# Rotary position embedding of a float32 [8, 2048, 16, 64] tensor

A Trainium2 kernel in Tile, and a series of changes to it. Each change is traced through the code, then its result is given.

The kernel gives each of 128 partitions 16 consecutive sequence rows of a batch and loads the 8 batches as float16 tiles through casting DMAs on the gpsimd queue, with five slots in `rope_io`. In batch 0 the first two rows of each partition take another way: a float32 load into `head` on the sync queue and a scalar-engine copy into the tile. `rotate` runs three vector operations: the swapped halves times the signed sine into `v`, the tile times the cosine in place, and their sum in place. Results go out by casting gpsimd stores, except that the last two rows of each partition in batch 7 are staged as float32 in `head` and leave on the sync queue. Tile derives the semaphores from reads and writes, and manual dependencies fix the order of the first loads and of the final stores.

## The reference

~~~python
import numpy as np
def setup_inputs():
    batch, seq_len, num_heads, head_dim = (8, 2048, 16, 64)
    return {'x': np.random.randn(batch, seq_len, num_heads, head_dim).astype(np.float32), 'cos': np.random.randn(seq_len, head_dim // 2).astype(np.float32), 'sin': np.random.randn(seq_len, head_dim // 2).astype(np.float32)}
def reference(x: np.ndarray, cos: np.ndarray, sin: np.ndarray) -> np.ndarray:
    head_dim = x.shape[-1]
    x1 = x[..., :head_dim // 2].copy()
    x2 = x[..., head_dim // 2:].copy()
    cos = cos[None, :, None, :].copy()
    sin = sin[None, :, None, :].copy()
    out1 = x1 * cos - x2 * sin
    out2 = x1 * sin + x2 * cos
    return np.concatenate([out1, out2], axis=-1).astype(np.float32)
import numpy as _np_drawn
_drawn = setup_inputs
def setup_inputs():
    _np_drawn.random.seed(165775339)
    return _drawn()
~~~

## The kernel

This version passes the check below.

~~~python
from contextlib import ExitStack
import concourse.bass as bass
import concourse.tile as tile
from concourse import bass_utils, mybir
from concourse._compat import with_exitstack
@with_exitstack
def kernel_body(
    ctx: ExitStack,
    tc: tile.TileContext,
    x: bass.AP,
    cos: bass.AP,
    sin: bass.AP,
    out: bass.AP,
):
    nc = tc.nc
    f16 = mybir.dt.float16
    f32 = mybir.dt.float32
    B, S, H, D = x.shape
    Dh = D // 2
    P = nc.NUM_PARTITIONS
    J = S // P
    NBUF = 5
    const_pool = ctx.enter_context(tc.tile_pool(name="rope_const", bufs=1))
    io_pool = ctx.enter_context(tc.tile_pool(name="rope_io", bufs=NBUF))
    tmp_pool = ctx.enter_context(tc.tile_pool(name="rope_tmp", bufs=1))
    JA = 2
    head = const_pool.tile([P, JA, H, D], f32)
    x0 = x[0].rearrange("(p j) h d -> p j (h d)", j=J)
    sin_f = const_pool.tile([P, J, Dh], f32)
    cos_f = const_pool.tile([P, J, Dh], f32)
    cos_h = const_pool.tile([P, J, Dh], f16)
    sin_h = const_pool.tile([P, J, D], f16)
    nc.sync.dma_start(out=sin_f, in_=sin.rearrange("(p j) d -> p j d", j=J))
    nc.sync.dma_start(
        out=head.rearrange("p j h d -> p (j h d)"),
        in_=x0[:, 0:JA, :].rearrange("p j f -> p (j f)"),
    )
    nc.sync.dma_start(out=cos_f, in_=cos.rearrange("(p j) d -> p j d", j=J))
    loads = []
    def load(b):
        xt = io_pool.tile([P, J, H, D], f16)
        j0 = JA if b == 0 else 0
        dma = nc.gpsimd.dma_start(
            out=xt[:, j0:J, :, :].rearrange("p j h d -> p (j h d)"),
            in_=x[b].rearrange("(p j) h d -> p j (h d)", j=J)[:, j0:J, :].rearrange("p j f -> p (j f)"),
        )
        loads.append(dma)
        return xt
    def store(b, xt, j0=0):
        return nc.gpsimd.dma_start(
            out=out[b].rearrange("(p j) h d -> p j (h d)", j=J)[:, j0:J, :].rearrange("p j f -> p (j f)"),
            in_=xt[:, j0:J, :, :].rearrange("p j h d -> p (j h d)"),
        )
    def rotate(xt, j0, j1):
        v = tmp_pool.tile([P, J, H, D], f16)
        n = j1 - j0
        js = slice(j0, j1)
        shape = [P, n, H, 2, Dh]
        sin_b = sin_h[:, js, :].rearrange("p j (e d) -> p j e d", e=2).unsqueeze(2).to_broadcast(shape)
        cos_b = cos_h[:, js, :].unsqueeze(2).to_broadcast([P, n, 2 * H, Dh])
        xe = xt[:, js, :, :].rearrange("p j h (e d) -> p j h e d", e=2)
        nc.vector.tensor_mul(
            out=v[:, js, :, :].rearrange("p j h (e d) -> p j h e d", e=2),
            in0=xe[:, :, :, ::-1, :],
            in1=sin_b,
        )
        xw = xt[:, js, :, :].rearrange("p j h (e d) -> p j (h e) d", d=Dh)
        nc.vector.tensor_mul(out=xw, in0=xw, in1=cos_b)
        xa = xt[:, js, :, :].rearrange("p j h d -> p (j h d)")
        nc.vector.tensor_add(out=xa, in0=xa, in1=v[:, js, :, :].rearrange("p j h d -> p (j h d)"))
    tiles = [load(0)]
    tiles.append(load(1))
    nc.scalar.copy(
        out=tiles[0][:, 0:JA, :, :].rearrange("p j h d -> p (j h d)"),
        in_=head.rearrange("p j h d -> p (j h d)"),
    )
    nc.scalar.copy(out=sin_h[:, :, Dh:D], in_=sin_f)
    nc.scalar.mul(out=sin_h[:, :, 0:Dh], in_=sin_f, mul=-1.0)
    nc.scalar.copy(out=cos_h, in_=cos_f)
    rotate(tiles[0], 0, JA)
    def part(b, j0, j1):
        return (
            out[b].rearrange("(p j) h d -> p j (h d)", j=J)[:, j0:j1, :].rearrange("p j f -> p (j f)"),
            tiles[b][:, j0:j1, :, :].rearrange("p j h d -> p (j h d)"),
        )
    ring = [loads[0], loads[1]]
    for b in range(2, NBUF):
        tiles.append(load(b))
        ring.append(loads[b])
    for a, b in zip(ring[1:], ring[:-1]):
        tc.add_manual_dep(
            a.ins,
            b.ins.name,
            mybir.DependencyInfo(mybir.DependencyClass.NoSync, mybir.DependencyReason.DATA),
            reason="order of the ring",
        )
    for b in range(B):
        rotate(tiles[b], JA if b == 0 else 0, J)
        if b < B - 1:
            store(b, tiles[b])
        if b + NBUF < B:
            tiles.append(load(b + NBUF))
    dst, src = part(B - 1, 0, 9)
    gate = nc.gpsimd.dma_start(out=dst, in_=src)
    dst, src = part(B - 1, 9, J - JA)
    rest = nc.gpsimd.dma_start(out=dst, in_=src)
    tc.add_manual_dep(
        rest.ins,
        gate.ins.name,
        mybir.DependencyInfo(mybir.DependencyClass.NoSync, mybir.DependencyReason.DATA),
        reason="order of the ring",
    )
    dst, src = part(B - 1, J - JA, J)
    nc.scalar.copy(out=head.rearrange("p j h d -> p (j h d)"), in_=src)
    end = nc.sync.dma_start(out=dst, in_=head.rearrange("p j h d -> p (j h d)"))
    tc.add_manual_dep(
        end.ins,
        gate.ins.name,
        mybir.DependencyInfo(mybir.DependencyClass.Sync, mybir.DependencyReason.DATA),
        reason="the last rows go out behind this part",
    )
_INS = ['x', 'cos', 'sin']
_OUTS = [((8, 2048, 16, 64), 'float32')]
def kernel(**inputs):
    import numpy as _np
    import concourse.bacc as _bacc
    import concourse.tile as _tile
    from concourse import mybir as _mybir
    from concourse.bass_utils import run_bass_kernel_spmd as _run
    nc = _bacc.Bacc("TRN2", target_bir_lowering=False, num_devices=1)
    arrays, args = {}, []
    for name in _INS:
        a = _np.ascontiguousarray(inputs[name])
        if a.dtype.kind in "iu":
            a = a.astype(_np.int64)
        arrays[f"in_{name}_dram"] = a
        args.append(nc.dram_tensor(f"in_{name}_dram", a.shape, _mybir.dt.from_np(a.dtype), kind="ExternalInput").ap())
    for i, (shape, dtype) in enumerate(_OUTS):
        dt = _mybir.dt.from_np(_np.dtype(dtype))
        args.append(nc.dram_tensor(f"out_{i}_dram", shape, dt, kind="ExternalOutput").ap())
    with _tile.TileContext(nc) as tc:
        kernel_body(tc, *args)
    r = _run(nc, [arrays], core_ids=[0])
    got = tuple(r.results[0][f"out_{i}_dram"] for i in range(len(_OUTS)))
    return got[0]
~~~

## The check

Each version is built for the chip and then run in the instruction-level simulator with its race detector on. The run must end, and the outputs must be finite and agree with the reference within bounds. A version can fail by a data race (a PSUM bank conflict among them), a semaphore race, a deadlock, NaN or inf, wrong values, a read of memory that it has not written, or a refusal by the build. The simulator fills memory that was never written with NaN and refuses most reads of bytes that still belong to an earlier tile. Tile gives a tile its slot at its first write; tiles of one tag take their slots in the order in which the code first writes them, while other ready work may be reordered; a deadlock over slots is found when the kernel is built.

## Change 1, to the kernel above

~~~diff
--- before.py
+++ after.py
@@ -97,7 +97,7 @@
     for b in range(B):
         rotate(tiles[b], JA if b == 0 else 0, J)
         if b < B - 1:
-            store(b, tiles[b])
+            store(b, tiles[b], 1 if b == 0 else 0)
         if b + NBUF < B:
             tiles.append(load(b + NBUF))
     dst, src = part(B - 1, 0, 9)
~~~

The store of batch 0 now starts at row 1 of each partition's `J` rows instead of row 0, while the stores of the other batches keep their ranges. Two things are to be checked: whether every row of `out[0]`, row 0 included, is written by some DMA, and whether rows 1 to `J` of `tiles[0]` are fully rotated when `store` reads them.

For `b == 0` the call is `store(b, tiles[b], 1 if b == 0 else 0)`, so `j0` is 1 and the destination slice `[:, j0:J, :]` covers rows 1 to 15 of the `J` = 16 rows that each partition owns. The other writers of `out` are the same call for `b` = 1 to 6 and the three DMAs built from `part(B - 1, ...)`, which all go to batch 7. No line names row 0 of `out[0]`, so sequence positions 0, 16, ..., 2032 of batch 0 have no writer.

Rows 0 and 1 of `tiles[0]` are rotated by `rotate(tiles[0], 0, JA)`, and rows 2 to 15 by the loop's `rotate` with `j0` = `JA`. Both stand before `store`, and Tile makes its read wait for those vector writes. Rows 1 to 15 therefore leave rotated, while the finished row 0 stays in SBUF.

The 128 missing rows, of 16 × 64 = 1024 elements each, keep what the output memory held: NaN in the simulator, arbitrary old data on a chip.

Verdict: it produces NaN or inf.

Result: the version produced NaN or inf.

~~~text
output 0 (8, 2048, 16, 64): relative error nan (under 2e-2 is asked for); farthest at (0, 0, 0, 0): nan for 0.16637498140335083; 131072 of 16777216 elements are not finite
~~~

## Change 2, to the kernel above

~~~diff
--- before.py
+++ after.py
@@ -69,6 +69,11 @@
         xa = xt[:, js, :, :].rearrange("p j h d -> p (j h d)")
         nc.vector.tensor_add(out=xa, in0=xa, in1=v[:, js, :, :].rearrange("p j h d -> p (j h d)"))
     tiles = [load(0)]
+    opening = nc.gpsimd.dma_start(
+        out=out[0].rearrange("(p j) h d -> p j (h d)", j=J)[0:P, 0, 0:1],
+        in_=nc.const_aps.tensor(0.0, [P, 1], f32),
+        allow_slow_non_contiguous=True,
+    )
     tiles.append(load(1))
     nc.scalar.copy(
         out=tiles[0][:, 0:JA, :, :].rearrange("p j h d -> p (j h d)"),
@@ -83,7 +88,17 @@
             out[b].rearrange("(p j) h d -> p j (h d)", j=J)[:, j0:j1, :].rearrange("p j f -> p (j f)"),
             tiles[b][:, j0:j1, :, :].rearrange("p j h d -> p (j h d)"),
         )
-    ring = [loads[0], loads[1]]
+    row = const_pool.tile([P, H * D], f32)
+    dst, src = part(0, 0, 1)
+    nc.scalar.copy(out=row, in_=src)
+    first = nc.sync.dma_start(out=dst, in_=row)
+    tc.add_manual_dep(
+        first.ins,
+        opening.ins.name,
+        mybir.DependencyInfo(mybir.DependencyClass.Sync, mybir.DependencyReason.DATA),
+        reason="the result replaces the zeros",
+    )
+    ring = [loads[0], opening, loads[1]]
     for b in range(2, NBUF):
         tiles.append(load(b))
         ring.append(loads[b])
@@ -97,7 +112,7 @@
     for b in range(B):
         rotate(tiles[b], JA if b == 0 else 0, J)
         if b < B - 1:
-            store(b, tiles[b])
+            store(b, tiles[b], 1 if b == 0 else 0)
         if b + NBUF < B:
             tiles.append(load(b + NBUF))
     dst, src = part(B - 1, 0, 9)
~~~

A small `opening` DMA writes zeros into row 0 of `out[0]`, the rotated row 0 then goes out through a new tile `row` on the sync queue, and the batch 0 store starts at row 1. Two things are to be checked: whether `first` lands after `opening` where they overlap, and whether `row` and `store` together cover all of `out[0]` with rotated values.

`opening` writes one element of row 0 in each partition, and `first` writes the whole row. The manual dependency between them has class `DependencyClass.Sync`, so `first` waits for the completion of `opening`. `first` carries row 0 after `rotate(tiles[0], 0, JA)`, and `store` with `j0` = 1 carries rows 1 to 15. Order and coverage both hold.

What decides is the memory for `row = const_pool.tile([P, H * D], f32)`. It has its own tag and takes 1024 × 4 bytes = 4 KiB per partition. `const_pool` already holds `head` at 8 KiB, `sin_f` and `cos_f` at 2 KiB each, `cos_h` at 1 KiB and `sin_h` at 2 KiB, so it grows from 15 to 19 KiB. `rope_io` needs 5 × 32 = 160 KiB.

The Trainium skill, "SBUF — State Buffer", gives about 208 KiB usable per partition, after 16 KiB of descriptor scratch. The first two pools leave about 29 KiB, while the single `v` tile of `rope_tmp` needs 16 × 1024 × 2 bytes = 32 KiB. The pool cannot be placed, and nothing runs.

Verdict: the build refuses it.

Result: the version was refused by the build.

~~~text
ValueError: Not enough space for pool "rope_tmp" with 32 kb per partition, max_allocated=0 in MemoryType.SB. There was 28.84375 kb per partition left
  Pool allocated at kernel.py:25
  line 157, in kernel: kernel_body(tc, *args)
~~~

## Change 3, to the kernel above

~~~diff
--- before.py
+++ after.py
@@ -24,25 +24,19 @@
     io_pool = ctx.enter_context(tc.tile_pool(name="rope_io", bufs=NBUF))
     tmp_pool = ctx.enter_context(tc.tile_pool(name="rope_tmp", bufs=1))
     JA = 2
-    head = const_pool.tile([P, JA, H, D], f32)
-    x0 = x[0].rearrange("(p j) h d -> p j (h d)", j=J)
+    tail = const_pool.tile([P, JA, H, D], f32)
     sin_f = const_pool.tile([P, J, Dh], f32)
     cos_f = const_pool.tile([P, J, Dh], f32)
     cos_h = const_pool.tile([P, J, Dh], f16)
     sin_h = const_pool.tile([P, J, D], f16)
     nc.sync.dma_start(out=sin_f, in_=sin.rearrange("(p j) d -> p j d", j=J))
-    nc.sync.dma_start(
-        out=head.rearrange("p j h d -> p (j h d)"),
-        in_=x0[:, 0:JA, :].rearrange("p j f -> p (j f)"),
-    )
     nc.sync.dma_start(out=cos_f, in_=cos.rearrange("(p j) d -> p j d", j=J))
     loads = []
     def load(b):
         xt = io_pool.tile([P, J, H, D], f16)
-        j0 = JA if b == 0 else 0
         dma = nc.gpsimd.dma_start(
-            out=xt[:, j0:J, :, :].rearrange("p j h d -> p (j h d)"),
-            in_=x[b].rearrange("(p j) h d -> p j (h d)", j=J)[:, j0:J, :].rearrange("p j f -> p (j f)"),
+            out=xt.rearrange("p j h d -> p (j h d)"),
+            in_=x[b].rearrange("(p j) h d -> p (j h d)", j=J),
         )
         loads.append(dma)
         return xt
@@ -69,11 +63,12 @@
         xa = xt[:, js, :, :].rearrange("p j h d -> p (j h d)")
         nc.vector.tensor_add(out=xa, in0=xa, in1=v[:, js, :, :].rearrange("p j h d -> p (j h d)"))
     tiles = [load(0)]
+    opening = nc.gpsimd.dma_start(
+        out=out[0].rearrange("(p j) h d -> p j (h d)", j=J)[0:P, 0, 0:1],
+        in_=nc.const_aps.tensor(0.0, [P, 1], f32),
+        allow_slow_non_contiguous=True,
+    )
     tiles.append(load(1))
-    nc.scalar.copy(
-        out=tiles[0][:, 0:JA, :, :].rearrange("p j h d -> p (j h d)"),
-        in_=head.rearrange("p j h d -> p (j h d)"),
-    )
     nc.scalar.copy(out=sin_h[:, :, Dh:D], in_=sin_f)
     nc.scalar.mul(out=sin_h[:, :, 0:Dh], in_=sin_f, mul=-1.0)
     nc.scalar.copy(out=cos_h, in_=cos_f)
@@ -83,7 +78,17 @@
             out[b].rearrange("(p j) h d -> p j (h d)", j=J)[:, j0:j1, :].rearrange("p j f -> p (j f)"),
             tiles[b][:, j0:j1, :, :].rearrange("p j h d -> p (j h d)"),
         )
-    ring = [loads[0], loads[1]]
+    def store_rows(b, j0, j1):
+        dst, src = part(b, j0, j1)
+        return nc.gpsimd.dma_start(out=dst, in_=src)
+    first = store_rows(0, 0, 1)
+    tc.add_manual_dep(
+        first.ins,
+        opening.ins.name,
+        mybir.DependencyInfo(mybir.DependencyClass.Sync, mybir.DependencyReason.DATA),
+        reason="the result replaces the zeros",
+    )
+    ring = [loads[0], opening, loads[1], first]
     for b in range(2, NBUF):
         tiles.append(load(b))
         ring.append(loads[b])
@@ -111,8 +116,8 @@
         reason="order of the ring",
     )
     dst, src = part(B - 1, J - JA, J)
-    nc.scalar.copy(out=head.rearrange("p j h d -> p (j h d)"), in_=src)
-    end = nc.sync.dma_start(out=dst, in_=head.rearrange("p j h d -> p (j h d)"))
+    nc.scalar.copy(out=tail.rearrange("p j h d -> p (j h d)"), in_=src)
+    end = nc.sync.dma_start(out=dst, in_=tail.rearrange("p j h d -> p (j h d)"))
     tc.add_manual_dep(
         end.ins,
         gate.ins.name,
~~~

Batch 0 is loaded whole by `load(0)`, `head` gives way to a `tail` staging tile, and an `opening` write of zeros and an early store `first` of row 0 join the ring. Two things are to be checked: whether `opening`, `first` and the full `store` of batch 0 are ordered where they overlap in `out[0]`, and whether `first` can precede `load(2)` in `ring` without a cycle of waits.

`opening` writes element 0 of row 0 in each partition, `first` all 1024 elements of that row, and `store` rows 0 to 15. `first` waits for the completion of `opening` through `DependencyClass.Sync`. `store` stands after both, and Tile turns the write-after-write overlap into semaphore waits; the Trainium skill, "DMA: Bandwidth & Descriptors", names the completion semaphore, not a shared queue, as what orders DMAs. `first` and `store` also send the same values, since the loop's `rotate` for batch 0 starts at row 2 and leaves row 0 alone. Row 0 ends rotated.

The ring runs `loads[0]`, `opening`, `loads[1]`, `first`, `loads[2]`, `loads[3]`, `loads[4]`. `first` needs `rotate(tiles[0], 0, JA)`, which needs `load(0)`, now covering rows 0 to 15, and `sin_h` and `cos_h`, filled by the scalar engine from two sync-queue loads. None of these lies behind `first`. Loads 0 to 4 take five free slots; `load(5)` is the first to reuse one, after `store` of batch 0. No wait points backwards.

`tail` takes the 8 KiB of `head` and is written by the final scalar copy before `end` reads it.

Verdict: it passes the check.

Result: the version passed the check.

## Change 4, to the kernel above

~~~diff
--- before.py
+++ after.py
@@ -69,6 +69,11 @@
         xa = xt[:, js, :, :].rearrange("p j h d -> p (j h d)")
         nc.vector.tensor_add(out=xa, in0=xa, in1=v[:, js, :, :].rearrange("p j h d -> p (j h d)"))
     tiles = [load(0)]
+    opening = nc.gpsimd.dma_start(
+        out=out[0].rearrange("(p j) h d -> p j (h d)", j=J)[0:P, 0, 0:1],
+        in_=nc.const_aps.tensor(0.0, [P, 1], f32),
+        allow_slow_non_contiguous=True,
+    )
     tiles.append(load(1))
     nc.scalar.copy(
         out=tiles[0][:, 0:JA, :, :].rearrange("p j h d -> p (j h d)"),
@@ -83,7 +88,17 @@
             out[b].rearrange("(p j) h d -> p j (h d)", j=J)[:, j0:j1, :].rearrange("p j f -> p (j f)"),
             tiles[b][:, j0:j1, :, :].rearrange("p j h d -> p (j h d)"),
         )
-    ring = [loads[0], loads[1]]
+    def store_rows(b, j0, j1):
+        dst, src = part(b, j0, j1)
+        return nc.gpsimd.dma_start(out=dst, in_=src)
+    first = store_rows(0, 0, 1)
+    tc.add_manual_dep(
+        first.ins,
+        opening.ins.name,
+        mybir.DependencyInfo(mybir.DependencyClass.Sync, mybir.DependencyReason.DATA),
+        reason="the result replaces the zeros",
+    )
+    ring = [loads[0], opening, loads[1], first]
     for b in range(2, NBUF):
         tiles.append(load(b))
         ring.append(loads[b])
~~~

An `opening` DMA of zeros and an early store `first` of rotated row 0 are added on the gpsimd queue and placed in `ring`, while `store` still writes all of batch 0. Two things are to be checked: whether the chain through `first` to `load(2)` is free of circular waits, and whether the writes of `opening`, `first` and `store` to row 0 of `out[0]` are ordered.

The ring becomes `loads[0]`, `opening`, `loads[1]`, `first`, `loads[2]`, `loads[3]`, `loads[4]`, and a ring edge asks only for a place behind the predecessor. `first` reads row 0 of `tiles[0]` after `rotate(tiles[0], 0, JA)`. That rotation needs rows 0 and 1, copied by the scalar engine from `head`, and `sin_h` and `cos_h`, made by the scalar engine; their sources arrive on the sync queue. Nothing in this chain needs `load(2)` or a later gpsimd DMA. The first five loads fill five empty `rope_io` slots, and `load(5)`, outside the ring, waits for the accessors of `tiles[0]`. The chain has no circle.

`opening` puts zeros in element 0 of row 0, and `first` carries a `DependencyClass.Sync` edge on it, so its 1024 elements go out after the zeros have landed. `store` of batch 0 follows in the code and rewrites the row; Tile tracks that write-after-write overlap and supplies the semaphores. Its source row is unchanged since `first`, because the loop's `rotate` for batch 0 covers rows 2 to 15. The rotated row is what remains.

Verdict: it passes the check.

Result: the version passed the check.

## Change 5, on top of change 4

~~~diff
--- before.py
+++ after.py
@@ -88,17 +88,17 @@
             out[b].rearrange("(p j) h d -> p j (h d)", j=J)[:, j0:j1, :].rearrange("p j f -> p (j f)"),
             tiles[b][:, j0:j1, :, :].rearrange("p j h d -> p (j h d)"),
         )
-    def store_rows(b, j0, j1):
-        dst, src = part(b, j0, j1)
-        return nc.gpsimd.dma_start(out=dst, in_=src)
-    first = store_rows(0, 0, 1)
+    row = head[:, 0, :, :].rearrange("p h d -> p (h d)")
+    dst, src = part(0, 0, 1)
+    nc.scalar.copy(out=row, in_=src)
+    first = nc.sync.dma_start(out=dst, in_=row)
     tc.add_manual_dep(
         first.ins,
         opening.ins.name,
         mybir.DependencyInfo(mybir.DependencyClass.Sync, mybir.DependencyReason.DATA),
         reason="the result replaces the zeros",
     )
-    ring = [loads[0], opening, loads[1], first]
+    ring = [loads[0], opening, loads[1]]
     for b in range(2, NBUF):
         tiles.append(load(b))
         ring.append(loads[b])
~~~

The early store `first` moves to the sync queue, reading a float32 copy of rotated row 0 placed in `head[:, 0]`, and leaves `ring`. Two things are to be checked: whether every reuse of `head` waits for the earlier readers of its bytes, and whether `first` and the full `store` of batch 0 are ordered where both write row 0 of `out[0]`.

`head` is filled by the sync-queue load and read by the scalar copy into rows 0 and 1 of `tiles[0]`. The new `nc.scalar.copy(out=row, in_=src)` overwrites `head[:, 0]`, but its `src` is row 0 after `rotate(tiles[0], 0, JA)`, which itself needed that first copy, so the old contents have been consumed. `first` then reads `head[:, 0]`. The final scalar copy writes all of `head` for batch 7, and Tile makes this write wait for `first`, a reader of the same bytes; `end` reads only after it. Every reuse is ordered. `row` is a view, so SBUF use does not grow, and `first` moves float32 to float32, so the sync queue performs no cast.

On `out[0]`, `first` waits for `opening` by its `DependencyClass.Sync` edge. `store` comes later in the code and overlaps both in row 0; Tile tracks write-after-write and inserts the semaphore waits across the two queues. Both carry the same float16 row widened to float32, as the loop's `rotate` for batch 0 begins at row 2. The zeros are replaced, and row 0 holds the rotated values.

Verdict: it passes the check.

Result: the version passed the check.

## Change 6, to the kernel above

~~~diff
--- before.py
+++ after.py
@@ -69,11 +69,12 @@
         xa = xt[:, js, :, :].rearrange("p j h d -> p (j h d)")
         nc.vector.tensor_add(out=xa, in0=xa, in1=v[:, js, :, :].rearrange("p j h d -> p (j h d)"))
     tiles = [load(0)]
+    opening = nc.gpsimd.dma_start(
+        out=out[0].rearrange("(p j) h d -> p j (h d)", j=J)[0:P, 0, 0:1],
+        in_=nc.const_aps.tensor(0.0, [P, 1], f32),
+        allow_slow_non_contiguous=True,
+    )
     tiles.append(load(1))
-    nc.scalar.copy(
-        out=tiles[0][:, 0:JA, :, :].rearrange("p j h d -> p (j h d)"),
-        in_=head.rearrange("p j h d -> p (j h d)"),
-    )
     nc.scalar.copy(out=sin_h[:, :, Dh:D], in_=sin_f)
     nc.scalar.mul(out=sin_h[:, :, 0:Dh], in_=sin_f, mul=-1.0)
     nc.scalar.copy(out=cos_h, in_=cos_f)
~~~

An `opening` DMA that writes zeros into row 0 of `out[0]` is added, and the `nc.scalar.copy` from `head` into the first `JA` rows of `tiles[0]` is removed. Two things are to be checked: whether `opening` lands before `store` writes the same bytes of `out[0]`, and whether rows 0 to `JA` of `tiles[0]` hold `x[0]` when `rotate` reads them.

`opening` writes one zero per partition at row 0 of `out[0]`, from a zero constant. `store` of batch 0 follows in the code and writes rows 0 to 15, including that element. Tile tracks this write-after-write overlap and makes `store` wait, so the zeros would be replaced. Nothing fails here.

`load(0)` sets `j0 = JA if b == 0 else 0`, so its DMA writes rows 2 to 15 of `tiles[0]`. Rows 0 and 1 of `x[0]` still arrive in `head` on the sync queue, but the diff removes the only instruction that carried them from `head` into the tile. `rotate(tiles[0], 0, JA)` then begins with a `tensor_mul` whose `in0=xe[:, :, :, ::-1, :]` covers rows 0 and 1, that is 2 × 1024 float16 elements per partition that no instruction has written. `tiles[0]` is also the first tile of `rope_io`, so no earlier tile filled its slot.

The simulator stops at this vector read of `xt`. A chip would rotate old SBUF contents and store them into two rows per partition of `out[0]`.

Verdict: it reads memory that it has not written, or goes out of bounds.

Result: the version read memory that it had not written, or went out of bounds.

~~~text
RuntimeError: Attempt to read data for sbuf tensor xt_72 (id: 11) accessed memory that's uninitialized
~~~
